# A change to a kernel

A Trainium2 kernel in raw Bass. Each change is traced through the code before it is run; then its result is given, and at the end why.

## The inputs

From the reference program:

~~~python
D_MODEL = 2048
BATCH = 1
SEQ = 256
DEPTH = 2
CHUNK = 64
N_A = max(1, DEPTH // 2)
N_B = DEPTH - N_A
EPS = 1e-6
PLE_DIM = 256
D_FF = 4 * D_MODEL
SSM_EXPAND = 2
D_INNER = SSM_EXPAND * D_MODEL
SSM_HEADDIM = 64
SSM_HEADS = D_INNER // SSM_HEADDIM
SSM_GROUPS = 8
SSM_STATE = 128
CONV_W = 4
GN = SSM_GROUPS * SSM_STATE
CONV_DIM = D_INNER + 2 * GN
IN_PROJ_DIM = D_INNER + CONV_DIM + SSM_HEADS
MLA_HEADS = 16
QK_NOPE = 128
QK_ROPE = 64
QK_HEAD = QK_NOPE + QK_ROPE
V_HEAD = 128
Q_LORA = 512
KV_LORA = 512
ROPE_THETA = 10000.0
Q_BLOCK = 128
kernel_name = 'yoco_mamba2_mla_hybrid'
~~~

The reference program's inputs, by name, type and shape:

~~~text
x: float32 [1, 256, 2048]
p: float32 [2, 1, 256, 256]
positions: int32 [1, 256]
ln_mix: float32 [2, 2048]
ln_mlp: float32 [2, 2048]
mlp_w1: float32 [2, 2048, 8192]
mlp_w2: float32 [2, 8192, 2048]
ple_norm: float32 [2, 2048]
ple_gate_w: float32 [2, 2048, 2048]
ple_proj_w: float32 [2, 256, 2048]
ssm_in_w: float32 [1, 2048, 10304]
ssm_conv_w: float32 [1, 4, 6144]
ssm_conv_b: float32 [1, 6144]
ssm_dt_bias: float32 [1, 64]
ssm_a_log: float32 [1, 64]
ssm_d: float32 [1, 64]
ssm_norm: float32 [1, 4096]
ssm_out_w: float32 [1, 4096, 2048]
kv_in_norm: float32 [2048]
w_dkv: float32 [2048, 512]
ckv_norm: float32 [512]
w_kr: float32 [2048, 64]
w_uk: float32 [512, 2048]
w_uv: float32 [512, 2048]
k_nope_norm: float32 [128]
k_rope_norm: float32 [64]
w_dq: float32 [1, 2048, 512]
cq_norm: float32 [1, 512]
w_uq: float32 [1, 512, 3072]
q_nope_norm: float32 [1, 128]
q_rope_norm: float32 [1, 64]
mla_out_w: float32 [1, 2048, 2048]
~~~

## The kernel

This version passes the check below. Parts that the changes do not touch are left out, as marked.

~~~python
import math
from contextlib import ExitStack, contextmanager
import numpy as np
import concourse.bass as bass
from concourse import mybir
F32, F32R, BF16, I32 = mybir.dt.float32, mybir.dt.float32r, mybir.dt.bfloat16, mybir.dt.int32
ALU, ACT, AX = mybir.AluOpType, mybir.ActivationFunctionType, mybir.AxisListType
P = 128
TOK, NT = 256, 2
D = 2048
KT = D // P
D_FF = 4 * D
PLE = 256
EPS = 1e-6
D_INNER, HEADS, HDIM, GROUPS, STATE, CONV_W = 2 * D, 64, 64, 8, 128, 4
# ... lines 16 to 21 left out
MH, NOPE, ROPE, VH, LORA = 16, 128, 64, 128, 512
QH = NOPE + ROPE
HALF = ROPE // 2
QUADS, QUAD = 4, 4
THETA = 10000.0
SCALE = float(QH) ** -0.5
NB = D // 512
RAW, SPL = 8, 4
# ... lines 30 to 42 left out
class Walk:
# ... lines 44 to 49 left out
    def tick(self, name):
        k = self.k.get(name, 0)
        self.k[name] = k + 1
        return k
    def now(self, name, less=0):
        return self.at(name, self.k.get(name, 0) - less)
# ... lines 56 to 79 left out
def trunk_kernel(nc, x, p, positions, ln_mix, ln_mlp, mlp_w1, mlp_w2, ple_norm, ple_gate_w, ple_proj_w,
# ... lines 81 to 84 left out
    with ctx:
# ... lines 86 to 91 left out
        xa = sb("xa_hi", [P, KT, TOK], F32R), sb("xa_lo", [P, KT, TOK], F32R)
        ya = sb("ya_hi", [P, KT, TOK], F32R), sb("ya_lo", [P, KT, TOK], F32R)
        raw = sb("raw", [P, RAW, 2, 512])
        w_hi, w_lo = sb("w_hi", [P, SPL, 2, 512], F32R), sb("w_lo", [P, SPL, 2, 512], F32R)
        pt = sb("pt_hi", [P, 2, TOK], F32R), sb("pt_lo", [P, 2, TOK], F32R)
        ident, upper = sb("ident", [P, P]), sb("upper", [P, P])
# ... lines 98 to 101 left out
        hq = sb("hq", [P, 10, HEADS])
        cos, sin = sb("cos", [P, NT, HALF]), sb("sin", [P, NT, HALF])
        ssq, rstd = sb("ssq", [P, 6, NT, NB]), sb("rstd", [P, 6, NT])
        power = sb("power", [P, 6, 16])
        r_sb, sq_sb, tmp = sb("r_sb", [P, NT, 512]), sb("sq_sb", [P, NT, 512]), sb("tmp", [P, 4, TOK])
# ... lines 107 to 121 left out
        bct = part(2, GROUPS, TOK)
        late = at[0]
# ... lines 124 to 126 left out
        bg, cbo = part(2, TOK), part(P)
        hqg, gng, gcv, ysum, yroot = part(10, GH), part(4), part(5, 4), part(NT), part(NT)
        xs_t = r_sb[:, :, :].rearrange("p t n -> p (t n)").rearrange("p (a b) -> p a b", a=4)
# ... lines 130 to 135 left out
        at[0] = late
        pad = [part(NT, HEADS) for _ in range(4)]
# ... lines 138 to 140 left out
        qf, sqf = part(NT, QUAD * QH), part(NT, QUAD * QH)
        q8, sq8 = (v.rearrange("p t n -> p (t n)").rearrange("p (n d) -> p n d", d=QH) for v in (qf, sqf))
        ktm, vtm = part(NT, 512), part(NT, 512)
        k_t, q_t = (v[:, :, :].rearrange("p t n -> p (t n)").rearrange("p (a b) -> p a b", a=QUAD)
                    for v in (r_sb, sq_sb))
        qr_t = tmp[:, :, :]
        qrp, kr_t = part(NT * QUAD, P), part(TOK)
# ... lines 148 to 153 stand in the diff
        tp = ctx.enter_context(nc.psum_tensor("tp", [P, 4, TOK], F32))
        mid = [ctx.enter_context(nc.psum_tensor(f"mid{n}", [P, 512], F32)) for n in range(2)]
# ... lines 156 to 161 stand in the diff
        first_tmp = (tmp[:, :, :], k_t, q_t, tmp[:, :, :])
        s_raw = [sem(f"loaded{n}") for n in range(RAW)]
        S = {n: sem(n) for n in (
            "hi",
            "lo",
            "used",
# ... lines 168 to 172 left out
            "Tp",
            "r",
            "sq",
            "hadd",
            "sums",
# ... lines 178 to 183 stand in the diff
            "gc",
            "c0",
            "cv",
            "si",
            "gp",
# ... lines 189 to 194 left out
            "mm",
# ... lines 196 to 198 left out
            "ys",
            "yr",
            "yn",
            "Tyt",
            "pj",
# ... lines 204 to 209 stand in the diff
            "Tkr",
            "krt",
            "hs",
            "st", "qrs",
            "qn", "kn",
# ... lines 215 to 229 left out
        def narrow(v):
            return v.rearrange("p k n -> p (k n)").rearrange("p (k n) -> p k n", n=64)
        @block.sync
        def _(sp):
            w = Walk(sp)
            def load(view, dst=lambda v: v):
                g = w.tick("G")
                if g >= RAW:
                    sp.wait_ge(S["lo"], w.at("G", g - RAW + 1))
                sp.dma_start(dst(raw[:, g % RAW]), view).then_inc(s_raw[g % RAW], 16)
            def unit(weight, cols, r0=0):
                v = row_tiles(weight)
                for k in range(KT // 2):
                    load(v[:, bass.ds(r0 + 2 * k, 2), cols])
            def rows4(weight, r0):
                v = row_tiles(weight)
                for n in range(NB):
# ... lines 247 to 266 left out
            load(row_tiles(in_w)[:, :, COL_DT:COL_DT + HEADS], narrow)
# ... lines 268 to 324 left out
        def _(pool):
            w = Walk(pool)
            def own(ins):
                ins.then_inc(S["po"], 1)
                w.tick("po")
                pool.wait_ge(S["po"], w.now("po"))
# ... lines 331 to 356 left out
            def stream_root(n):
                pool.wait_ge(S["sums"], (n + 1) * NB)
# ... lines 359 to 361 left out
                root(rstd[:, n], D, rstd[:, n]).then_inc(S["rs"], 1)
# ... lines 363 to 366 left out
            with w.rounds(GROUPS, {"po": 2}) as i:
                pool.wait_ge(S["cv"], i + 4)
                pool.tensor_copy(gcv, taps_t[:, :, bass.ds(i * 4, 4)]).then_inc(S["gc"], 1)
                pool.wait_ge(S["tm"], i + NB)
# ... lines 371 to 382 left out
            root(small[:, 4:6], ROPE, small[:, 10:12]).then_inc(S["crs"], 1)
# ... lines 384 to 386 left out
            with w.rounds(QUADS, {"po": 10}) as i:
# ... lines 388 to 401 left out
                pool.tensor_tensor(qrp4[:, :, :, HALF:ROPE], qrp4[:, :, :, HALF:ROPE], a, ALU.add)\
# ... lines 403 to 406 left out
            for n in range(NB):
                pool.wait_ge(S["hadd"], HADDS - NB + 1 + n)
                pool.dma_start(o[:, :, c512(512 * n)], h[:, :, c512(512 * n)]).then_inc(S["outd"], 16)
            pool.wait_ge(S["outd"], 16 * NB)
        @block.scalar
        def _(act):
            w = Walk(act)
            def own(ins):
                ins.then_inc(S["ac"], 1)
                w.tick("ac")
                act.wait_ge(S["ac"], w.now("ac"))
            def split(cols=512):
                g = w.tick("G")
                act.wait_ge(s_raw[g % RAW], w.at("G", g, RAW) * 16 + 16)
                if g >= SPL:
                    act.wait_ge(S["used"], w.at("G", g - SPL + 1))
                act.activation(w_hi[:, g % SPL, :, 0:cols], raw[:, g % RAW, :, 0:cols], ACT.Copy)\
                    .then_inc(S["hi"], 1)
            def unit(jobs=None, halves=8, cols=512):
                before = w.k.get("G", 0)
                for n in range(halves):
                    split(cols)
                    for job in (jobs or {}).get(n, ()):
                        job(before)
            def take(dst, pair, signal, func=ACT.Copy, n=None, late=0, root=None):
                def job(before):
                    act.wait_ge(S["used"], w.at("G", before + late))
                    for t in range(NT):
                        scale = 1.0 if n is None else rstd[:, n, t:t + 1]
                        last = act.activation(dst(t), acc[pair][t][:, 0:dst(t).free_size()], func, scale=scale)
                    w.tick(signal)
                    last.then_inc(S[signal], 1)
                return job
            def act_hi(dst, src=None, event=None):
                def job(before=None):
                    name = event or "tm"
                    act.wait_ge(S[name], w.at(name, w.tick(name) + 1))
                    w.tick("ahi")
                    act.activation(dst, tmp[:, :, :] if src is None else src, ACT.Copy)\
                        .then_inc(S["ahi"], 1)
                return job
            def squares(src, dst, signal):
# ... lines 449 to 451 left out
                w.busy["junk"] = signal, w.tick(signal) + 1
                for t in range(NT):
                    last = act.activation(junk[:, t, 0:src(t).free_size()], src(t), ACT.Square, accum_out=dst(t))
                last.then_inc(S[signal], 1)
            def sums(n, blk, event="hadd"):
                def job(before=None):
                    if event == "hadd":
                        act.wait_ge(S["hadd"], w.at("hadd", w.tick("hadd") + 1))
                    squares(lambda t: h[:, t, c512(512 * blk)], lambda t: ssq[:, n, t, blk:blk + 1], "sums")
                return job
            def tiles(dst, blk):
                return dst[0][:, 4 * blk:4 * blk + 4]
            for t in range(NT):
                act.dma_start(h[:, t], x[0, t * P:(t + 1) * P, :]).then_inc(S["xin"], 16)
            for n, v in enumerate((ssm_dt_bias[0], ssm_a_log[0], ssm_d[0], q_rope_norm[0], k_rope_norm)):
                act.dma_start(bc[:, n], v.partition_broadcast(P)).then_inc(S["loads"], 16)
            act.dma_start(pos_i[:, :], positions[0].rearrange("(t p) -> p t", p=P),
                          allow_slow_non_contiguous=True).then_inc(S["loads"], 16)
# ... lines 470 to 478 stand in the diff
                act.activation(cos[:, :, :], turns, ACT.Sin).then_inc(S["rope"], 1)
                act.wait_ge(S["rs"], 1)
            def softplus(before):
                act.wait_ge(S["dt_x"], 1)
                act.activation(pad[1], pad[1], ACT.Exp)
                act.activation(bc[:, 1], bc[:, 1], ACT.Exp).then_inc(S["dt_e"], 1)
                act.wait_ge(S["dt_u"], 1)
                act.activation(pad[3], pad[2], ACT.Ln).then_inc(S["dt_ln"], 1)
            def weights(before):
                act.wait_ge(S["dt_w"], 1)
                act.activation(hq[:, WGT:WGT + 2], pad[0], ACT.Exp).then_inc(S["dt_exp"], 1)
            def rows_out(pair, after_x=False):
                rows = take(lambda t: r_sb[:, t], pair, "xr", n=0)
                def job(before):
                    if after_x:
                        act.wait_ge(S["Tb"], w.at("Tb", w.tick("Tb") + 1))
                    rows(before)
                return job
            def conv_first(taps):
                def job(before=None):
                    act.wait_ge(S["Tc"], w.at("Tc", w.tick("Tc") + 1))
                    if taps is gcv:
                        act.wait_ge(S["gc"], w.at("gc", w.tick("gc") + 1))
                    for j in range(4):
                        last = act.activation(tmp[:, j], tp[:, j], ACT.Identity,
                                              scale=taps[:, CONV_W - 1, j:j + 1],
                                              bias=taps[:, CONV_W, j:j + 1])
                    w.tick("c0")
                    last.then_inc(S["c0"], 1)
                return job
            def conv_silu(dst):
                def job(before=None):
                    act.wait_ge(S["cv"], w.at("cv", w.tick("cv") + 1))
                    w.tick("si")
                    act.activation(dst, tmp[:, :, :], ACT.Silu).then_inc(S["si"], 1)
                return job
            def decays(b):
                def job(before=None):
                    act.wait_ge(S["seg"], w.at("seg", w.tick("seg") + 1))
                    if b == 0:
                        act.wait_ge(S["gp"], w.at("gp", w.tick("gp") + 1))
                    for n in range(GH):
                        last = act.activation(dec[b][:, n], mid[n // 4][:, P * (n % 4):P * (n % 4) + P],
                                              ACT.Exp, bias=hqg[:, NCS + b, n:n + 1])
                    w.tick("ex")
                    last.then_inc(S["ex"], 1)
                return job
            def cb_between(before=None):
                act.wait_ge(S["Tcb"], w.at("Tcb", w.tick("Tcb") + 1))
                w.tick("off")
                act.activation(cbo, tflat[:, P:2 * P], ACT.Copy).then_inc(S["off"], 1)
            def y_sums(before=None):
                act.wait_ge(S["yg"], w.at("yg", w.tick("yg") + 1))
                squares(lambda t: sq_sb[:, t], lambda t: ysum[:, t:t + 1], "ys")
            gate_z = take(lambda t: sz[:, t], "A", "sz", func=ACT.Silu, n=0)
# ... lines 534 to 540 stand in the diff
                unit(conv_jobs("BA"[n % 2], static[:, :, 4 * n:4 * n + 4],
                               bct[:, n // 2, 4 * (n % 2):4 * (n % 2) + 4]))
            unit(conv_jobs("B", gcv, xs_t))
            unit({3: [gate_z], 5: [decays(0)], 7: [cb_between]})
            unit({0: [decays(1)], 4: [rows_out("B", True)],
                  7: [y_sums, act_hi(tiles(ya, 0)), conv_first(gcv), conv_silu(xs_t)]})
            with w.rounds(GROUPS - 2, SSD_ROUND):
                unit({3: [gate_z], 6: [decays(0)]})
                unit({0: [cb_between], 1: [decays(1)], 7: [y_sums]})
                unit({3: [act_hi(tiles(ya, 0))], 4: [rows_out("B", True)], 6: [conv_first(gcv)],
# ... lines 551 to 555 left out
            def mlp(layer, pp, first):
                n = 1 + 3 * layer
                src = tp[:, :, :]
                def middle(pair, j):
                    return {3: [take(lambda t: r_sb[:, t], pair, "r", ACT.Relu, n)],
                            5: [act_hi(tiles(ya, j), src, "Tu")]}
# ... lines 562 to 576 left out
            def gates(layer, pp):
                n = 2 + 3 * layer
                def product(j):
                    return take(lambda t: prj[:, t, c512(512 * j)], pp[j % 2], "pj", late=j + 1)
                def gate(j):
                    take_gate = take(lambda t: r_sb[:, t], pp[j % 2], "gs", ACT.Sigmoid, n)
                    def job(before):
                        if layer and j:
                            act.wait_ge(S["hadd"], w.at("hadd", w.tick("hadd") + 1))
                        take_gate(before)
# ... lines 587 to 598 left out
                    unit(jobs)
                if layer == 0:
                    unit({3: [gate(3)], 6: [sums(n + 1, 3), act_hi(tiles(ya, 3))]})
                else:
                    gate(3)(w.k["G"])
# ... lines 604 to 614 stand in the diff
                  3: [take_c(lambda t: r_sb[:, t], "B", 0)],
                  4: [act_hi(tiles(xa, 2))], 6: [act_hi(tiles(xa, 3))]})
            start = w.k["G"]
            split()
# ... lines 619 to 627 stand in the diff
                act.wait_ge(S["Tq"], w.at("Tq", w.tick("Tq") + 1))
                w.tick("qt")
                act.activation(dst, tp[:, :, :], ACT.Copy, scale=gain).then_inc(S["qt"], 1)
            def exps(j):
                act.wait_ge(S["mx"], w.at("mx", w.tick("mx") + 1))
                b = STAT + 8 * (j % 2)
                act.activation(prob[j % 2][:, 0:P], mid[j % 2][:, 0:P], ACT.Exp, scale=SCALE,
                               bias=small[:, b + 2:b + 3], accum_out=small[:, b + 4:b + 5])
                w.tick("pe")
                act.activation(prob[j % 2][:, P:3 * P], mid[j % 2][:, P:3 * P], ACT.Exp, scale=SCALE,
                               bias=small[:, b + 3:b + 4], accum_out=small[:, b + 5:b + 6])\
                    .then_inc(S["pe"], 1)
            def prob_copy():
                act.wait_ge(S["Tpt"], w.at("Tpt", w.tick("Tpt") + 1))
                w.tick("ptc")
                act.activation(prob_t, tflat[:, 0:3 * P], ACT.Copy).then_inc(S["ptc"], 1)
            def take_heads(start):
                jobs = (take(lambda t: qf[:, t, 0:512], "A", "ev", late=2),
                        take(lambda t: qf[:, t, 512:512 + Q2], "B", "ev", late=4),
                        take(lambda t: ktm[:, t], "A", "ev", late=6), take(lambda t: vtm[:, t], "B", "ev", late=8))
                qa, qb, keys, values = [lambda job=job: job(start) for job in jobs]
                def squared(job, dst, src):
                    def both():
                        job()
                        act.wait_ge(S["ev"], w.now("ev"))
                        w.tick("hs")
                        act.activation(dst, src, ACT.Square).then_inc(S["hs"], 1)
                    return both
                return qa, squared(qb, sqf, qf), squared(keys, ksq, ktm), values
            def attend(i, beside):
                def out_hi(j):
                    head = slice(i * QUAD + j, i * QUAD + j + 1) if isinstance(i, int) else \
                        bass.ds(i * QUAD + j, 1)
                    act_hi(ya[0][:, head], tflat[:, 512:512 + TOK], "To")()
# ... lines 662 to 672 left out
            split()
            split()
            qb()
            act.wait_ge(S["Tkr"], 1)
            act.activation(kr_t, tflat[:, 0:TOK], ACT.Copy).then_inc(S["krt"], 1)
            split()
            split()
            keys()
            values()
            split()
            split()
            short_split = lambda: split(Q2)
            with w.rounds(QUADS - 1, QUAD_ROUND) as i:
                qa, qb, keys, values = take_heads(w.k["G"] - 2)
                attend(i, {2: [short_split], 3: [short_split, split, qa], 4: [split], 5: [qb, split],
                           6: [keys], 9: [split], 14: [split, split]})
                values()
            attend(QUADS - 1, {1: [split], 2: [split], 3: [split], 4: [split], 5: [split],
                               7: [split], 8: [split], 10: [split], 11: [split], 13: [split]})
# ... lines 692 to 697 left out
        def _(dve):
            w = Walk(dve)
            def own(ins):
                ins.then_inc(S["dv"], 1)
                w.tick("dv")
                dve.wait_ge(S["dv"], w.now("dv"))
            def on(event, n=None):
                dve.wait_ge(S[event], w.at(event, w.tick(event) + 1))
            def signal(ins, event):
                w.tick(event)
                ins.then_inc(S[event], 1)
            def rest(cols=512):
                g = w.tick("G")
                dve.wait_ge(S["hi"], w.at("G", g + 1))
                dve.tensor_tensor(w_lo[:, g % SPL, :, 0:cols], raw[:, g % RAW, :, 0:cols],
                                  w_hi[:, g % SPL, :, 0:cols].bitcast(F32), ALU.subtract).then_inc(S["lo"], 1)
            def unit(jobs=None, halves=8, cols=512):
                before = w.k.get("G", 0)
                for n in range(halves):
                    rest(cols)
                    for job in (jobs or {}).get(n, ()):
                        job(before)
            def tiles(dst, blk):
                return dst[0][:, 4 * blk:4 * blk + 4], dst[1][:, 4 * blk:4 * blk + 4]
            def lo(dst, src=None):
                def job(before=None):
                    on("ahi")
                    signal(dve.tensor_tensor(dst[1], tmp[:, :, :] if src is None else src,
                                             dst[0].bitcast(F32), ALU.subtract), "act")
                return job
            def gain(col, event="Th"):
                def job(before=None):
                    on(event)
                    g = gng if col is None else vt[:, col:col + 4]
                    signal(dve.tensor_tensor(tmp[:, :, :], tp[:, :, :],
                                             g.unsqueeze(2).to_broadcast([P, 4, TOK]), ALU.mult), "tm")
                return job
            def add(pair, blk, late=0):
                def job(before):
                    dve.wait_ge(S["used"], w.at("G", before + late))
                    for t in range(NT):
                        v = h[:, t, c512(512 * blk)]
                        last = dve.tensor_tensor(v, acc[pair][t][:, :], v, ALU.add)
                    signal(last, "hadd")
                return job
            on("Tv")
            for n, cols in enumerate(V_ROWS):
                last = dve.tensor_copy(vt[:, P * n:P * n + cols], tbank[:, P * n:P * n + cols])
            last.then_inc(S["vt"], 1)
            dve.wait_ge(S["vt"], 1)
            def first_gain(blk):
                on("Th")
                if blk == NB - 1:
                    dve.wait_ge(S["act"], 1)
                for m, psum in enumerate(first_psum[blk]):
                    g = vt[:, V_MIX + 4 * blk + 2 * m:V_MIX + 4 * blk + 2 * m + 2]
                    last = dve.tensor_tensor(first_tmp[blk][:, 2 * m:2 * m + 2], psum,
                                             g.unsqueeze(2).to_broadcast([P, 2, TOK]), ALU.mult)
                signal(last, "tm")
            def first_lo(blk):
                lo(tiles(xa, blk), first_tmp[blk])()
# ... lines 759 to 762 left out
            def rope_angles(before):
# ... lines 764 to 773 left out
                for bits in (5, 14, 23, 34):
                    c = round(rest_of * 2 ** bits) / 2 ** bits
                    rest_of -= c
                    own(dve.scalar_tensor_tensor(ang, turns, -c, ang, ALU.mult, ALU.add))
                own(dve.tensor_scalar(ang, ang, PI_IN, -PI_IN, ALU.min, ALU.max))
                own(dve.scalar_tensor_tensor(turns, ang, -1.0, ang, ALU.mult, ALU.max))
# ... lines 780 to 788 stand in the diff
            def dt_log(before):
                dve.wait_ge(S["dt_e"], 1)
                own(dve.tensor_scalar(pad[2], pad[1], 1.0, None, ALU.add))
                dve.tensor_scalar(hq[:, WGT:WGT + 2], pad[2], -1.0, TINY, ALU.add, ALU.add).then_inc(S["dt_u"], 1)
                dve.wait_ge(S["dt_u"], 1)
                own(dve.reciprocal(hq[:, WGT:WGT + 2], hq[:, WGT:WGT + 2]))
                own(dve.tensor_tensor(pad[1], pad[1], hq[:, WGT:WGT + 2], ALU.mult))
                dve.wait_ge(S["dt_ln"], 1)
                own(dve.scalar_tensor_tensor(pad[1], pad[3], TINY, pad[1], ALU.add, ALU.mult))
                own(dve.scalar_tensor_tensor(hq[:, DT:DT + 2], pad[0], 0.0, pad[1], ALU.max, ALU.add))
                dve.scalar_tensor_tensor(hq[:, DA:DA + 2], hq[:, DT:DT + 2], -1.0,
                                         bc[:, 1].unsqueeze(1).to_broadcast([P, NT, HEADS]),
                                         ALU.mult, ALU.mult).then_inc(S["dt_a"], 1)
            def dt_sums(before):
                dve.wait_ge(S["Tcs"], 1)
                cs = tbank[:, 0:NT * HEADS].rearrange("p (t n) -> p t n", t=NT)
# ... lines 805 to 807 left out
                dve.tensor_tensor(pad[0][:, 0], tbank[:, 2 * HEADS:3 * HEADS], hq[:, NCS], ALU.add)
                dve.tensor_copy(pad[0][:, 1], cs[:, 1]).then_inc(S["dt_w"], 1)
            def conv_taps(taps, lags):
                def job(before=None):
                    if lags[0] == 1:
                        on("c0")
                    for d in lags:
                        for j in range(4):
                            v = tmp[:, j, d:TOK]
                            last = dve.scalar_tensor_tensor(v, tp[:, j, 0:TOK - d],
                                                            taps[:, CONV_W - 1 - d, j:j + 1], v,
                                                            ALU.mult, ALU.add)
                        if d < lags[-1]:
                            own(last)
                    if lags[-1] == CONV_W - 1:
                        signal(last, "cv")
                    else:
                        own(last)
# ... lines 826 to 828 left out
            def x_dt(before=None):
                on("gp")
                on("Tb")
                for t in range(NT):
                    v = ttok[:, t].rearrange("p (h d) -> p h d", h=GH)
                    last = dve.tensor_tensor(xdt[:, t], v, heads(v, DT + t), ALU.mult)
# ... lines 835 to 837 left out
            def decay_cb(b):
                def job(before=None):
                    on("ex")
                    if b == 0:
                        on("off")
                    v = tflat[:, 2 * P * b:2 * P * b + P].unsqueeze(1).to_broadcast([P, GH, P])
                    last = dve.tensor_tensor(dec[b], v, dec[b], ALU.mult)
                    if b == 1:
                        signal(last, "mm")
                return job
            def y_gate(before=None):
                on("Ty")
                dve.tensor_tensor(carried, tbank.rearrange("p (h d) -> p h d", h=GH),
                                  heads(carried, WGT + 1), ALU.mult)
                for t in range(NT):
                    last = dve.tensor_tensor(sq_sb[:, t], mid[t][:, :], sq_sb[:, t], ALU.add)
# ... lines 854 to 909 left out
                    def job(before):
                        on("gs")
                        if j == 0:
                            dve.wait_ge(S["pj"], 4 * layer + 4)
                        own(dve.tensor_tensor(r_sb[:, :, :], r_sb[:, :, :], prj[:, :, c512(512 * j)], ALU.mult))
                        v = h[:, :, c512(512 * j)]
                        signal(dve.tensor_tensor(v, v, r_sb[:, :, :], ALU.add), "hadd")
# ... lines 917 to 940 left out
            def normal_cq(before):
                normalised(r_sb, 6, 1).then_inc(S["cn"], 1)
# ... lines 943 to 970 left out
            rotate(two(krp), two(kr_tm), cos[:, :, :], sin[:, :, :], pad_a, pad_b).then_inc(S["cn"], 1)
# ... lines 972 to 989 left out
            def attend(i, beside):
# ... lines 991 to 996 left out
                def probabilities(j):
                    on("pe")
# ... lines 999 to 1003 left out
                def out_lo(j):
                    head = slice(i * QUAD + j, i * QUAD + j + 1) if isinstance(i, int) else \
                        bass.ds(i * QUAD + j, 1)
                    lo((ya[0][:, head], ya[1][:, head]), tflat[:, 512:512 + TOK].unsqueeze(1))()
# ... lines 1008 to 1031 left out
            unit({3: [add("A", 0, 2)]}, halves=QUAD)
            unit({1: [add("B", 1)], 3: [gain(V_MLP + 16)], 4: [lo(tiles(xa, 0))],
                  6: [gain(V_MLP + 20)], 7: [lo(tiles(xa, 1))]})
            unit({3: [add("A", 2)], 5: [gain(V_MLP + 24)], 6: [lo(tiles(xa, 2))]})
            mlp(1, "AB", {3: [add("B", 3)], 5: [gain(V_MLP + 28)], 6: [lo(tiles(xa, 3))]})
            gates(1, "AB")
        @block.tensor
        def _(pe):
            w = Walk(pe)
            def hold(banks, event):
                for b in banks:
                    if b in w.busy:
                        name, k = w.busy[b]
                        pe.wait_ge(S[name], w.at(name, k))
                k = w.tick(event) + 1
                for b in banks:
                    w.busy[b] = event, k
            def on(event):
                pe.wait_ge(S[event], w.at(event + "'", w.tick(event + "'") + 1))
            def chunk(x, tile, pair, first, last, cols=512, view=None, k_n=2, signal=True):
                g = w.tick("G")
                pe.wait_ge(S["lo"], w.at("G", g + 1))
                hi, lo_ = w_hi[:, g % SPL], w_lo[:, g % SPL]
                if view:
                    hi, lo_ = view(hi), view(lo_)
                for k in range(k_n):
                    for t in range(NT):
                        rows = slice(t * P, t * P + P)
                        dst = acc[pair][t][:, 0:cols]
                        xh, xl = x[0][:, tile + k, rows], x[1][:, tile + k, rows]
                        wh, wl = hi[:, k, 0:cols], lo_[:, k, 0:cols]
                        pe.matmul(dst, xh, wh, start=first and k == 0, stop=False)
# ... lines 1064 to 1069 stand in the diff
                    if need and n % 2 == 0:
                        pe.wait_ge(S["act"], w.at("act", need[n // 2]))
                    chunk(x, 2 * n, pair, n == 0, n == 7)
                    for job in (jobs or {}).get(n, ()):
                        job()
            def flip(src, per, n, m):
                for j in range(n):
                    for t in range(m):
                        last = pe.transpose(per(j, t), src(j, t), ident[:, :])
# ... lines 1079 to 1081 left out
            def turn_h(blk, updates):
                def job():
                    if updates:
                        pe.wait_ge(S["hadd"], updates)
                    hold("T", "act")
                    flip(lambda j, t: h[:, t, 512 * blk + P * j:512 * blk + P * j + P], feature, 4, NT)\
                        .then_inc(S["Th"], 1)
# ... lines 1089 to 1091 left out
            hold("T", "vt")
            for n, cols in enumerate(V_ROWS):
                last = pe.transpose(tbank[:, n * P:n * P + cols], vrows[0:cols, n], ident[0:cols, 0:cols])
            last.then_inc(S["Tv"], 1)
            pe.wait_ge(S["xin"], 16 * NT)
            for blk in range(NB):
                if blk == 0:
                    hold("T", "act")
                else:
                    w.skip("act")
# ... lines 1102 to 1110 stand in the diff
                for t in range(NT):
                    pe.matmul(tbank[:, t * HEADS:(t + 1) * HEADS], upper[:, :], hq[:, DA + t], start=True, stop=True)
                pe.matmul(tbank[:, NT * HEADS:(NT + 1) * HEADS], upper[:, P - 1:P].to_broadcast([P, P]),
                          hq[:, DA], start=True, stop=True).then_inc(S["Tcs"], 1)
            def turn_rows():
                on("xr")
                hold("T", "cv")
                flip(lambda j, t: r_sb[:, t, P * j:P * j + P], feature, 4, NT).then_inc(S["Tc"], 1)
            def turn_back():
                on("si")
                hold("T", "xd")
                flip(lambda j, t: xs_t[:, j, t * P:t * P + P], lambda j, t: ttok[:, t, P * j:P * j + P], 4, NT)\
                    .then_inc(S["Tb"], 1)
            def exponents(b):
                def job():
                    if b == 0:
                        on("gp")
                    hold("M", "ex")
                    for m in range(2):
                        pe.matmul(mid[m][:, :], identb[:, :], maskb[:, :].unsqueeze(1).to_broadcast([P, 4, P]),
                                  start=True, stop=False)
                        for n in range(4):
                            a = hqg[:, DA + b, 4 * m + n:4 * m + n + 1].to_broadcast([P, P])
                            last = pe.matmul(mid[m][:, n * P:n * P + P], a, upper[:, :], start=False, stop=n == 3)
                    last.then_inc(S["seg"], 1)
                return job
            def c_b():
                hold("T", "mm")
                pe.matmul(tflat[:, 0:TOK], bg[:, 0, 0:P], bg[:, 1, :], start=True, stop=True)
                pe.matmul(tflat[:, TOK:TOK + P], bg[:, 0, P:TOK], bg[:, 1, P:TOK], start=True, stop=True)\
                    .then_inc(S["Tcb"], 1)
            def y_products():
                hold(("T", "M"), "yg")
# ... lines 1144 to 1147 left out
                pe.matmul(tbank, cbo, xw.rearrange("p h d -> p (h d)"), start=True, stop=True)\
                    .then_inc(S["Ty"], 1)
            def turn_y():
                on("yn")
                hold("T", "act")
                flip(lambda j, t: sq_sb[:, t, P * j:P * j + P], feature, 4, NT).then_inc(S["Tyt"], 1)
            def out_piece(jobs, pairs):
                pe.wait_ge(S["act"], w.now("act"))
                for n in range(NB):
                    hold(pairs[n % 2], "hadd")
                    for k in range(2):
                        chunk(ya, 2 * k, pairs[n % 2], k == 0, k == 1)
# ... lines 1160 to 1166 stand in the diff
            w.skip("si'", 4)
            unit(xa, "A", "sz", {1: [turn_rows]})
            unit(xa, "B", "xr", {0: [turn_back], 1: [exponents(0)], 3: [c_b], 4: [exponents(1)], 7: [y_products]})
            unit(xa, "A", "sz", {4: [turn_y], 6: [turn_rows]})
            with w.rounds(GROUPS - 2, SSD_ROUND):
                out_piece({1: [turn_back], 2: [exponents(0)], 4: [c_b], 5: [exponents(1)]}, "BA")
                unit(xa, "B", "xr", {0: [y_products], 6: [turn_y]})
                unit(xa, "A", "sz", {2: [turn_rows]})
# ... lines 1175 to 1179 left out
            def mlp(layer, pp, last_turn):
                def turn_middle():
                    on("sq")
                    hold("T", "act")
                    flip(lambda j, t: sq_sb[:, t, P * j:P * j + P], feature, 4, NT).then_inc(S["Tu"], 1)
                def turn_p():
                    pe.wait_ge(S["pin"], 16 * (layer + 1))
                    hold("T", "act")
# ... lines 1188 to 1205 left out
                for n in range(NB):
                    hold(pp[n % 2], "pj")
                    chunk(pt, 0, pp[n % 2], True, True)
# ... lines 1209 to 1214 left out
                w.skip("hadd", NB)
                return base
            base = mlp(0, "BA", turn_h(3, 32))
            unit(ya, "B", "ev", {2: [turn_h(3, base + 8)], 4: [turn_h(0, 0)], 6: [turn_h(1, 0)]}, needs(3))
            def turn_c(n):
                def job():
                    src = (r_sb, sq_sb)[n]
                    pe.wait_ge(S["cn"], n + 1)
                    hold("T", "act")
# ... lines 1224 to 1231 stand in the diff
                                                           (xa, "A", 4, 512), (xa, "B", 4, 512))):
                    for k in range(2):
                        if k == 0:
                            hold(pair, "ev")
                        chunk(x, tile + 2 * k, pair, k == 0, k == 1, cols)
                        yield
            def fill(chunks, n=1):
                for _ in range(n):
# ... lines 1240 to 1248 stand in the diff
            hold("T", "krt")
            flip(lambda j, t: krp[:, t], lambda j, t: tflat[:, t * P:t * P + P], 1, NT).then_inc(S["Tkr"], 1)
            fill(chunks, 3)
            pe.wait_ge(S["krt"], 1)
            def attend(chunks, plan):
                plan, taken_out = iter(plan), w.k["ev"]
                def beside():
                    fill(chunks, next(plan))
# ... lines 1257 to 1259 left out
                for src, event in ((q4[:, :, :, 0:NOPE], "qn"), (r4, "qrot"), (k4, "kn")):
                    on(event)
                    hold("TU", "qt")
                    flip(lambda j, t: src[:, t, j], feature, QUAD, NT).then_inc(S["Tq"], 1)
                    beside()
                def scores(j):
                    if j >= 2:
                        pe.wait_ge(S["pe"], w.now("pe", 1 - j))
                    if j == 0:
                        pe.wait_ge(S["qt"], w.now("qt"))
# ... lines 1270 to 1276 left out
                def turn_probabilities(j):
                    on("pn")
                    hold("T", "ptc")
                    for n in range(3):
                        last = pe.transpose(tflat[:, n * P:n * P + P], prob[j % 2][:, n * P:n * P + P], ident[:, :])
                    last.then_inc(S["Tpt"], 1)
                def weigh(j):
                    if j == 0:
                        pe.wait_ge(S["ev"], w.at("ev", taken_out))
                    pe.wait_ge(S["ptc"], w.now("ptc"))
                    hold("U", "act")
                    v = [vtm[:, t, j * VH:(j + 1) * VH] for t in range(NT)]
                    o = tflat[:, 512:512 + TOK]
                    pe.matmul(o, v[0], prob_t[:, 0:TOK], start=True, stop=False)
                    pe.matmul(o[:, P:TOK], v[1], prob_t[:, TOK:3 * P], start=False, stop=True)\
# ... lines 1292 to 1304 left out
                w.busy["T"] = w.busy["U"]
            w.busy["T"] = w.busy["U"] = "act", w.k["act"]
            with w.rounds(QUADS - 1, QUAD_ROUND):
                attend(heads(), (1, 1, 1, 1, 1, 1, 1, 0, 0, 1))
            def out_rows(tiles):
                for pair in "AB":
                    if tiles[0] == 0:
                        hold(pair, "hadd")
                    for k in tiles:
                        chunk(ya, k, pair, k == 0, k == KT - 2)
# ... lines 1315 to 1338 left out
~~~

## The check

Each version is built for the chip and then run in the instruction-level simulator with its race detector on. The run must end, and the outputs must be finite and agree with the reference within bounds. A version can fail by a data race, a semaphore race, a deadlock, NaN or inf, wrong values, a read of memory that it has not written, or a refusal by the build. The simulator fills memory that was never written with NaN and refuses most reads of bytes that still belong to an earlier tile.

## Change 1, to the kernel above

~~~diff
--- before.py
+++ after.py
@@ -148,6 +148,7 @@
         prob = [part(3 * P), part(3 * P)]
         prob_t = part(3 * P)
         kr_tm, krp = part(NT, ROPE), part(NT, P)
+        krow_t = sqf[0:ROPE, 0, 0:TOK]
         ksq = part(NT, 512)
         bank = [ctx.enter_context(nc.psum_tensor(f"acc{n}", [P, 512], F32)) for n in range(4)]
         acc = {"A": bank[0:2], "B": bank[2:4]}
@@ -156,6 +157,7 @@
         tflat = tp[:, :, :].rearrange("p a b -> p (a b)")
         ttok = tflat.rearrange("p (t n) -> p t n", t=NT)
         tbank = tflat[:, 0:512]
+        dt_t = r_sb[0:HEADS, 0, 0:TOK]
         pairs = lambda v: v[:, :].rearrange("p (a b) -> p a b", a=2)
         first_psum = ((tp[:, 0:2], tp[:, 2:4]), (pairs(mid[0]), pairs(mid[1])),
                       (pairs(bank[2]), pairs(bank[3])), (pairs(bank[0]), pairs(bank[1])))
@@ -178,6 +180,8 @@
             "rs",
             "dv", "ac", "po",
             "setup", "vec", "loads", "xin", "pin", "Tv", "vt", "rope_arg", "rope",
+            "nt",
+            "Tn",
             "dt_x", "dt_e", "dt_u", "dt_ln", "dt_a", "Tcs", "dt_w", "dt_exp",
             "xr",
             "Tc",
@@ -204,6 +208,7 @@
             "gs",
             "outd",
             "ev",
+            "kt",
             "csq",
             "crs",
             "cn",
@@ -470,9 +475,14 @@
             act.wait_ge(S["xin"], 16 * NT)
             for blk in range(NB):
                 act_hi(tiles(xa, blk), first_tmp[blk])()
+            split()
             for blk in range(NB):
                 sums(0, blk, None)()
-            split()
+            def take_narrow(dst, pair, late=1):
+                def job(before):
+                    act.wait_ge(S["used"], before + late)
+                    act.activation(dst, acc[pair][0][0:HEADS, 0:TOK], ACT.Copy).then_inc(S["nt"], 1)
+                return job
             def rope_sines(before):
                 act.wait_ge(S["rope_arg"], 1)
                 act.activation(sin[:, :, :], ang, ACT.Sin)
@@ -534,7 +544,7 @@
             def conv_jobs(pair, taps, dst):
                 return {3: [rows_out(pair)], 5: [conv_first(taps)], 7: [conv_silu(dst)]}
             static = taps_t[:, :, D_INNER // P:]
-            unit({3: [rope_sines], 5: [softplus]})
+            unit({2: [take_narrow(dt_t, "A", 0)], 3: [rope_sines], 5: [softplus]})
             for n in range(4):
                 if n == 1:
                     weights(None)
@@ -604,11 +614,19 @@
             mlp(0, "BA", {1: [sums(1, 1), act_hi(tiles(xa, 1))], 3: [sums(1, 2), act_hi(tiles(xa, 2))],
                           5: [sums(1, 3), act_hi(tiles(xa, 3))]})
             gates(0, "BA")
-            def take_c(dst, pair, col, late=0):
+            def take_c(dst, pair, col):
                 def job(before):
                     act.wait_ge(S["rs"], 4)
-                    take(dst, pair, "ev", n=3, late=late)(before)
-                    act.wait_ge(S["ev"], w.now("ev"))
+                    if pair:
+                        take(dst, pair, "ev", n=3)(before)
+                        act.wait_ge(S["ev"], w.now("ev"))
+                    else:
+                        act.wait_ge(S["Tn"], 2)
+                        for t in range(NT):
+                            last = act.activation(dst(t), tbank[:, t * ROPE:(t + 1) * ROPE], ACT.Copy,
+                                                  scale=rstd[:, 3, t:t + 1])
+                        last.then_inc(S["kt"], 1)
+                        act.wait_ge(S["kt"], 1)
                     squares(dst, lambda t: small[:, col + t:col + t + 1], "csq")
                 return job
             unit({0: [act_hi(tiles(xa, 0))], 2: [act_hi(tiles(xa, 1))],
@@ -619,9 +637,10 @@
             act_hi(tiles(ya, 3))()
             split()
             take_c(lambda t: sq_sb[:, t], "A", 2)(start)
+            take_narrow(krow_t, "B")(start)
             split()
             split(Q2)
-            take_c(lambda t: kr_tm[:, t], "B", 4, late=1)(start)
+            take_c(lambda t: kr_tm[:, t], None, 4)(start)
             split(Q2)
             act_hi(tiles(xa, 1))()
             def copied(dst, gain):
@@ -780,9 +799,9 @@
                 dve.tensor_scalar(turns, turns, -1.0, math.pi / 2, ALU.mult, ALU.add).then_inc(S["rope_arg"], 1)
             def dt_row(before):
                 dve.wait_ge(S["rs"], 1)
-                dve.wait_ge(S["used"], 1)
+                dve.wait_ge(S["Tn"], 1)
                 for t in range(NT):
-                    last = dve.scalar_tensor_tensor(pad[0][:, t], acc["A"][t][:, 0:HEADS], rstd[:, 0, t:t + 1],
+                    last = dve.scalar_tensor_tensor(pad[0][:, t], tbank[:, t * HEADS:(t + 1) * HEADS], rstd[:, 0, t:t + 1],
                                                     bc[:, 0], ALU.mult, ALU.add)
                 own(last)
                 dve.scalar_tensor_tensor(pad[1], pad[0], -1.0, pad[0], ALU.mult, ALU.min).then_inc(S["dt_x"], 1)
@@ -1064,6 +1083,26 @@
                         pe.matmul(dst, xh, wl, start=False, stop=False)
                         mm = pe.matmul(dst, xl, wh, start=False, stop=last and k == k_n - 1)
                 mm.then_inc(S["used"], 1)
+            def narrow_chunk(x, pair, need=0):
+                hold(pair, "nt")
+                g = w.tick("G")
+                pe.wait_ge(S["lo"], g + 1)
+                hi, lo_ = narrow(w_hi[:, g % SPL]), narrow(w_lo[:, g % SPL])
+                dst = acc[pair][0][0:HEADS, 0:TOK]
+                for k in range(KT):
+                    if need and k % 4 == 0:
+                        pe.wait_ge(S["act"], need + k // 4)
+                    pe.matmul(dst, hi[:, k], x[0][:, k], start=k == 0, stop=False)
+                    pe.matmul(dst, lo_[:, k], x[0][:, k], start=False, stop=False)
+                    mm = pe.matmul(dst, hi[:, k], x[1][:, k], start=False, stop=k == KT - 1)
+                mm.then_inc(S["used"], 1)
+            def turn_narrow(src, event):
+                on("nt")
+                hold("T", event)
+                for t in range(NT):
+                    last = pe.transpose(tbank[:, t * HEADS:(t + 1) * HEADS], src[:, t * P:t * P + P],
+                                        ident[0:HEADS, 0:HEADS])
+                last.then_inc(S["Tn"], 1)
             def unit(x, pair, event, jobs=None, need=None):
                 hold(pair, event)
                 for n in range(8):
@@ -1102,9 +1141,7 @@
                 src = lambda j, t: h[:, t, 512 * blk + P * j:512 * blk + P * j + P]
                 dst = lambda j, t: first_psum[blk][j // 2][:, j % 2, t * P:t * P + P]
                 flip(src, dst, 4, NT).then_inc(S["Th"], 1)
-            pe.wait_ge(S["act"], NB)
-            hold("A", "dt_x")
-            chunk(xa, 0, "A", True, True, HEADS, narrow, KT)
+            narrow_chunk(xa, "A", 1)
             def cumulative():
                 pe.wait_ge(S["dt_a"], 1)
                 hold("T", "dt_w")
@@ -1160,7 +1197,7 @@
                         for job in jobs.get(2 * n + k, ()):
                             job()
             pe.wait_ge(S["setup"], 2)
-            unit(xa, "B", "xr")
+            unit(xa, "B", "xr", {1: [lambda: turn_narrow(dt_t, "dt_x")]})
             for n in range(3):
                 unit(xa, "AB"[n % 2], "xr", {0: [cumulative], 1: [turn_rows]} if n == 0 else {1: [turn_rows]})
             unit(xa, "B", "xr", {1: [turn_rows]})
@@ -1224,8 +1261,7 @@
                     flip(lambda j, t: src[:, t, P * j:P * j + P], feature, 4, NT).then_inc(S["Th"], 1)
                 return job
             unit(xa, "A", "ev", {0: [turn_h(2, 0)], 2: [turn_h(3, 0)], 6: [turn_c(0)]}, needs(2))
-            hold("B", "ev")
-            chunk(xa, 0, "B", True, True, ROPE, narrow, KT)
+            narrow_chunk(xa, "B")
             pe.wait_ge(S["act"], w.k["act"])
             def heads(jobs=None):
                 for n, (x, pair, tile, cols) in enumerate(((ya, "A", 12, 512), (ya, "B", 12, Q2),
@@ -1240,9 +1276,11 @@
                     next(chunks)
             chunks = heads()
             fill(chunks)
+            turn_narrow(krow_t, "kt")
+            fill(chunks)
             turn_c(1)()
             c_kv = w.k["act"]
-            fill(chunks, 3)
+            fill(chunks, 2)
             pe.wait_ge(S["act"], c_kv)
             fill(chunks)
             pe.wait_ge(S["cn"], 3)
~~~

### Trace

1. The diff, in order.
 - `krow_t = sqf[0:ROPE, 0, 0:TOK]`: a view, 64 partitions by 256 fp32.
 - `dt_t = r_sb[0:HEADS, 0, 0:TOK]`: a view of `r_sb`.
 - Semaphores `nt`, `Tn`, `kt` are added.
 - ACT: the first `split()` moves ahead of the four `sums`; `take_narrow` copies `acc[pair][0][0:64, 0:256]` to SBUF and adds to `nt`.
 - ACT: the first unit gains `2: [take_narrow(dt_t, "A", 0)]`.
 - ACT: `take_c` with no pair reads `tbank` after `Tn` 2 and signals `kt`; `take_narrow(krow_t, "B")` is added.
 - DVE: `dt_row` waits on `Tn` and reads `tbank`.
 - PE: `narrow_chunk` and `turn_narrow` are new; the dt and k-rope projections use them; `fill` counts become 1, 1, 2.

2. Operands of `narrow_chunk`. `narrow` turns one slot [128, 2, 512] into [128, 16, 64], so `hi[:, k]` is a 128 by 64 stationary operand and `x[0][:, k]` a 128 by 256 moving one, both F32R. The result is 64 by 256 fp32, 1 KiB per partition, inside one bank. For k = 0, 7 and 15 the three products are hi·xh, lo·xh and hi·xl; `start` is set only on the first product and `stop` on the last. The terms match the old product, transposed. By the Trainium skill's PSUM page, the first matmul clears bits over the bank and the quadrants it writes, here 0 and 1, which is all this group uses.

3. Does the dt product overwrite bank 0 too early? `first_psum[3]` is banks 0 and 1, read by `first_gain(3)`. The old wait for `act` 4 is gone: `hold("A", "nt")` finds no busy entry, and k = 0 needs only `act` 1. `first_gain(3)` itself waits for `act` 1, so that wait alone would leave a race. But `pe.wait_ge(S["lo"], g + 1)` with g = 0 comes first. `lo` 1 needs `hi` 1, and the ACT split that gives it stands after four `act_hi` calls, the last of which waits for `tm` 4. That count is signalled by the last operation of `first_gain(3)`. VectorE's queue is strict FIFO in the skill, and the signal rides on the second of the two reads. The `lo` wait closes it.

4. Are the x tiles there? `need + k // 4` gives `act` 1, 2, 3, 4 at k = 0, 4, 8, 12, the four blocks of `xa`. Each `act` increment follows `on("ahi")`, so both halves are written. Later users of bank pair B (`first_psum[2]`) come after `act` 4 on the same queue.

5. Is `dt_t` free when ACT writes it? `first_tmp[1]` is `k_t`, the same `r_sb` bytes. ACT has G = 1 before the unit, so `take_narrow` waits for `used` 1, hence for the matmuls issued after `act` 4; DVE's `lo` of block 1 is finished. ACT's own earlier read is what that `lo` waited for. The next printed write of `r_sb`, `rows_out` in the following unit, waits for `used` 9, whose matmuls come after `turn_narrow` on PE; the skill states that matmuls complete in program order. It closes.

6. `turn_narrow(dt_t, "dt_x")` runs after PE chunks g = 1 and 2. `on("nt")` waits for 1, given by ACT after split g = 3, which needs no freed slot since 3 < 4. `hold("T", ...)` waits for `act` 1, which comes after the reader of block 0 in `tp`. Each transpose takes [64, 128] with a 64 by 64 identity into [128, 64]; columns 0 to 127 of `tbank` are filled. `dt_row` reads exactly those, one PSUM tensor per instruction.

7. Can `dt_row` wait for ever? `Tn` 1 needs `lo` 3, so `dt_row` must stand after DVE's rest of g = 2. Its place in the DVE unit is left out. ACT's consumers sit at positions 3 and 5, and `take_narrow` depends on no DVE work beyond `lo` 1. No printed line forms a cycle.

8. Bank release. The next A user waits for `nt` 1, the ACT copy. `cumulative` takes T and waits for `dt_x` 1, which comes after `own(last)` in `dt_row`. Does the earlier `split` break `sums`? They read `h` only, still precede `rope_sines`' wait for `rs`, and `take_narrow` uses no `rstd`.

9. The k-rope product. `hold("B", "nt")` waits for the `ev` of the cq take, then registers `nt` 2. The preceding unit with `needs(2)` has covered all `xa` tiles. Plain `g + 1` instead of `w.at` is an absolute count outside `rounds`, as the retained `pe.wait_ge(S["act"], w.k["act"])` also is. ACT waits for `used` start + 1: `start` is G after the A unit and this chunk has g = start, so the count is its own completion.

10. Who else holds `krow_t`? The printed writer of `sqf` is `squared`, later on ACT, after `take_c` has waited for `Tn` 2, so PE has read it by then. Whether earlier-phase arrays share those bytes is in lines left out; gates of layer 0 are finished by then through `hadd`, `Th`, `tm`, since ACT has executed the `ya` block waits.

11. Cycle check at g = start. ACT has issued splits up to start + 3 before it waits for `Tn` 2. PE needs chunk start + 1 (`lo` start + 2, and `ev` 2 from the A take, issued earlier), then `nt` 2, also earlier. Nothing in that chain waits on ACT's later work. `turn_c(1)` now follows chunk start + 2; ACT's split for it precedes the wait. DVE's order there is left out.

12. Counts. PE drops one `ev` hold and ACT drops one `ev` tick, so both stay equal. `kt` reaches 1 once; `turn_c(1)` waits for it before rewriting T. The heads' B chunk waits for `nt` 2. The fills sum to 4 before `c_kv`'s wait, as before. `csq` keeps its three signals. Each new semaphore has one incrementing engine, in order.

13. Weighing. No printed line yields a fault. The riskiest access is the matmul into bank 0 after only `act` 1, closed by the `lo` wait through `hi` and `tm` 4. What remains open is DVE placement in left-out lines. The forecast is a pass.

Verdict before the run: it passes the check (chance of passing: 80 in 100).

### Result

The version passed the check.

## Why change 1 passed

A near version deadlocked:

~~~text
DeadlockException: Deadlock detected!
simulate(): machine quiescent with 27 timeline(s) still parked — deadlock:
  core 0 I-11968: parked on SemWait { wait: SyncWait { sync_type: semaphore, id: 168, ant_name: Some("ev"), wait_mode: sem_ge_imm, wait_value: Some(4), wait_reg: None }, receive_overhead_ns: 29 }
  core 0 I-15454: parked on SemWait { wait: SyncWait { sync_type: semaphore, id: 109, ant_name: Some("lo"), wait_mode: sem_ge_reg, wait_value: None, wait_reg: Some("SP_tmp_1255") }, receive_overhead_ns: 0 }
[cut]
~~~

From that version to this one:

~~~diff
--- before.py
+++ after.py
@@ -209,4 +209,5 @@
             "outd",
             "ev",
+            "kt",
             "csq",
             "crs",
@@ -619,4 +620,5 @@
                     if pair:
                         take(dst, pair, "ev", n=3)(before)
+                        act.wait_ge(S["ev"], w.now("ev"))
                     else:
                         act.wait_ge(S["Tn"], 2)
@@ -624,7 +626,6 @@
                             last = act.activation(dst(t), tbank[:, t * ROPE:(t + 1) * ROPE], ACT.Copy,
                                                   scale=rstd[:, 3, t:t + 1])
-                        w.tick("ev")
-                        last.then_inc(S["ev"], 1)
-                    act.wait_ge(S["ev"], w.now("ev"))
+                        last.then_inc(S["kt"], 1)
+                        act.wait_ge(S["kt"], 1)
                     squares(dst, lambda t: small[:, col + t:col + t + 1], "csq")
                 return job
@@ -1276,5 +1277,5 @@
             chunks = heads()
             fill(chunks)
-            turn_narrow(krow_t, "ev")
+            turn_narrow(krow_t, "kt")
             fill(chunks)
             turn_c(1)()
~~~

The place most easily broken is the hand-over of `tbank` after `turn_narrow(krow_t, "kt")`. `hold` numbers an event in PE program order, so that number must equal ACT's signalling order.

On PE, the B unit takes `ev` 1 and the A unit `ev` 2. The first `fill(chunks)` holds A for `ev` 3, the later `qa` take. ACT runs `take_c(lambda t: kr_tm[:, t], None, 4)` before any head take.

In the near version that narrow read carried `last.then_inc(S["ev"], 1)`, so it made `ev` 3, while `turn_narrow(krow_t, "ev")` had recorded T as free at `ev` 4. `hold("T", "act")` in `turn_c(1)` then waits for 4, which only `qa` could give. ACT stands before `qa` at `act_hi(tiles(xa, 1))()`, which needs the `tm` that follows `turn_c(1)`. That closes the cycle.

The message prints a wait on `ev` with `wait_value: Some(4)`; that I-11968 is this PE wait is likely, since no engine is named. I-15454, on `lo` with an `SP_tmp_1255` register, is likely a stalled load.

Here `last.then_inc(S["kt"], 1)` and `turn_narrow(krow_t, "kt")` give T its own count: T is free at `kt` 1, and `ev` 3 is left to `qa` on both engines. The rule comes from the code of `hold` and the order of ACT's takes. A chip run of either version: not run.

The trace in hindsight. The forecast was right. Step 12 decided it: `kt` reaches 1 once and `turn_c(1)` waits for it, with `ev` dropped once on each engine. It compared totals and did not set the order of the `ev` signals beside the order of the holds, which is where the near version failed. Step 3 relied on the left-out DVE order for `tm` 4, step 7 on the left-out place of `dt_row`, step 9 on the unprinted body of `needs`, step 10 on left-out earlier users of the `sqf` bytes, and step 11 on DVE's left-out order. The pass settles these doubts for the simulator's run only.

To carry over. When a new PSUM hand-over shares a counted semaphore with others, check that the order in which the holder numbers its events is the order in which the other engine signals them; equal totals do not show it.
